# A change to a kernel

A Trainium2 kernel in raw Bass. Each change is traced through the code before it is run; then its result is given, and at the end why.

## The inputs

From the reference program:

~~~python
D_MODEL = 1024
BATCH = 1
SEQ = 1024
DEPTH = 1
BRANCH_WIDTH = D_MODEL // 2
N_BRANCHES = 3
GM_CHUNK = 128
GM_GROUPS = 8
GM_GROUP_DIM = BRANCH_WIDTH // GM_GROUPS
DN_HEADS = 4
DN_HEAD_DIM = BRANCH_WIDTH // DN_HEADS
DN_CHUNK = 64
CONV_WIDTH = 4
SB_HEADS = 8
SB_HEAD_DIM = BRANCH_WIDTH // SB_HEADS
SB_BLOCK = 128
D_FF = 4 * D_MODEL
NORM_EPS = 1e-6
PROJ_SIZES = (BRANCH_WIDTH, BRANCH_WIDTH, BRANCH_WIDTH, BRANCH_WIDTH, BRANCH_WIDTH, BRANCH_WIDTH, DN_HEADS, DN_HEADS, BRANCH_WIDTH, BRANCH_WIDTH, BRANCH_WIDTH, N_BRANCHES * D_MODEL)
P_IN = 9 * BRANCH_WIDTH + 2 * DN_HEADS + N_BRANCHES * D_MODEL
kernel_name = "hybrid_gated_gmlp_deltanet_stickbreaking"
_drawn_inputs = setup_inputs
def setup_inputs(seed: int = 0) -> dict:
    key = jax.random.key(seed)
    ks = jax.random.split(key, 16)
    f32 = jnp.float32
    nrm = lambda k, shp: jax.random.normal(k, shp, f32)
    x = nrm(ks[0], (BATCH, SEQ, D_MODEL))
    norm_g = 1.0 + 0.05 * nrm(ks[1], (DEPTH, 4, D_MODEL))
    w_in = nrm(ks[2], (DEPTH, D_MODEL, P_IN)) * D_MODEL ** -0.5
    b_in = 0.01 * nrm(ks[3], (DEPTH, P_IN))
    sgu_ln_g = 1.0 + 0.05 * nrm(ks[4], (DEPTH, BRANCH_WIDTH))
    sgu_ln_b = 0.01 * nrm(ks[5], (DEPTH, BRANCH_WIDTH))
    w_spatial = nrm(ks[6], (DEPTH, GM_GROUPS, GM_CHUNK, GM_CHUNK)) * GM_CHUNK ** -0.5
    b_spatial = 1.0 + 0.05 * nrm(ks[7], (DEPTH, GM_GROUPS, GM_CHUNK))
    conv_w = nrm(ks[8], (DEPTH, CONV_WIDTH, 3 * BRANCH_WIDTH)) * CONV_WIDTH ** -0.5
    a_log = jnp.log(jax.random.uniform(ks[9], (DEPTH, DN_HEADS), f32, 1.0, 16.0))
    dt = jnp.exp(jax.random.uniform(ks[10], (DEPTH, DN_HEADS), f32, float(np.log(1e-3)), float(np.log(1e-1))))
    dt_bias = dt + jnp.log(-jnp.expm1(-dt))
    dn_norm_g = 1.0 + 0.05 * nrm(ks[11], (DEPTH, DN_HEAD_DIM))
    w_branch = nrm(ks[12], (DEPTH, N_BRANCHES, BRANCH_WIDTH, D_MODEL)) * BRANCH_WIDTH ** -0.5
    w_out = nrm(ks[13], (DEPTH, D_MODEL, D_MODEL)) * D_MODEL ** -0.5
    w_ff1 = nrm(ks[14], (DEPTH, D_MODEL, D_FF)) * D_MODEL ** -0.5
    w_ff2 = nrm(ks[15], (DEPTH, D_FF, D_MODEL)) * D_FF ** -0.5
    return {"x": x, "norm_g": norm_g, "w_in": w_in, "b_in": b_in,
            "sgu_ln_g": sgu_ln_g, "sgu_ln_b": sgu_ln_b, "w_spatial": w_spatial, "b_spatial": b_spatial,
            "conv_w": conv_w, "a_log": a_log, "dt_bias": dt_bias, "dn_norm_g": dn_norm_g,
            "w_branch": w_branch, "w_out": w_out, "w_ff1": w_ff1, "w_ff2": w_ff2}
def setup_inputs(seed=0):
    import zlib
    import numpy as np
    out = dict(_drawn_inputs(seed))
    spreads = {}
    factors = {'b_in': 4.605, 'sgu_ln_g': 4.056, 'sgu_ln_b': 8.0, 'b_spatial': 2.834, 'dn_norm_g': 2.815}
    for name, (base, spread) in spreads.items():
        noise = np.random.default_rng([zlib.crc32(name.encode()), seed]).standard_normal(out[name].shape)
        drawn = base * np.exp(spread * noise) if base else spread * noise
        out[name] = jnp.asarray(drawn.astype(out[name].dtype))
    for name, factor in factors.items():
        out[name] = (out[name] * factor).astype(out[name].dtype)
    return out
~~~

## The kernel

This version passes the check below. Parts that the changes do not touch are left out, as marked.

~~~python
import concourse.bass as bass
from concourse import mybir
from contextlib import ExitStack
import numpy as np
P = 128
D = 1024
S = 1024
KT = D // P
HALF = 512
BW = 512
EPS = 1e-6
NCH = S // P
# ... lines 13 to 45 left out
def hybrid_decoder_layer(nc, xT, w_stream, w_bd, w_spT, cols_in, consts_in, outT):
# ... lines 47 to 56 left out
    top = ExitStack()
    scope = [top]
    def sb(name, shape, dt=f32):
        return scope[0].enter_context(nc.sbuf_tensor(name, shape, dt))
    def sem(name):
        return top.enter_context(nc.semaphore(name))
    with top:
# ... lines 64 to 66 left out
        ones = sb("ones", [P, P])
# ... lines 68 to 79 left out
        early = ExitStack()
        early.__enter__()
        scope[0] = early
        stage = [sb(f"stage{s}", [P, S]) for s in range(2)]
        rstd0 = sb("rstd0", [P, S])
        scope[0] = ExitStack()
        with scope[0]:
            x_sb = sb("x_sb", [P, KT, S])
        scope[0] = ExitStack()
        with scope[0]:
# ... lines 90 to 101 left out
        scope[0] = ExitStack()
        with scope[0]:
# ... lines 104 to 112 left out
            d_kb = sb("d_kb", [P, NCH, P])
# ... lines 114 to 116 left out
            d_T = sb("d_T", [P, NCH, P])
            d_wt = sb("d_wt", [P, NCH, P])
            d_r = [sb(f"d_r{s}", [P, S]) for s in range(2)]
            d_tail = sb("d_tail", [P, NCH])
# ... lines 121 to 130 stand in the diff
            a_q, a_k = [sb("a_q0", [P, S])], [sb("a_k0", [P, S])]
            a_vT = sb("a_vT", [P, S])
            a_v = sb("a_v", [P, NCH, P])
            a_b = [sb(f"a_b{s}", [P, HALF]) for s in range(4)]
# ... lines 135 to 143 left out
        scope[0] = ExitStack()
        with scope[0]:
# ... lines 146 to 163 left out
        scope[0] = ExitStack()
        with scope[0]:
# ... lines 166 to 172 left out
        outer = ExitStack()
        with outer:
            scope[0] = outer
# ... lines 176 to 180 left out
            scope[0] = ExitStack()
            with scope[0]:
                x_fin = sb("x_fin", [P, KT, S])
            scope[0] = ExitStack()
            with scope[0]:
# ... lines 186 to 190 left out
            scope[0] = ExitStack()
            with scope[0]:
# ... lines 193 to 195 left out
            scope[0] = ExitStack()
            with scope[0]:
# ... lines 198 to 201 left out
        scope[0] = top
        def bank(name):
            return top.enter_context(nc.psum_tensor(name, [P, HALF], f32))
# ... lines 205 to 208 left out
        d_bank = [bank("dn0"), bank("dn1")]
# ... lines 210 to 223 left out
        x_hi, x_lo, x_sq, x_sum = sem("x_hi"), sem("x_lo"), sem("x_sq"), sem("x_sum")
        x_ss, x_ln, x_root = sem("x_ss"), sem("x_ln"), sem("x_root")
        ht_sum, ht_ready, ht_hi, ht_lo = sem("ht_sum"), sem("ht_ready"), sem("ht_hi"), sem("ht_lo")
        x_in = [sem(f"x_in{r}") for r in range(8)]
        gw_load, gu_load = sem("gw_load"), sem("gu_load")
# ... lines 229 to 234 stand in the diff
        dn_dve, dn_out = sem("dn_dve"), sem("dn_out")
        dn_eg, dn_min = sem("dn_eg"), sem("dn_min")
        dn_tt, dn_b = ([sem(f"{n}{g}") for g in range(2)] for n in ("dn_tt", "dn_b"))
# ... lines 238 to 294 left out
        def split_hi(act, n, s, free=False):
# ... lines 296 to 298 left out
            nc.scalar.activation(w_hi[s][:], w_raw[s][:].rearrange("p (k c) -> p k c", k=KT), ACT.Copy).then_inc(hi_ready[s], 1)
        def split_lo(dve, n, s):
            dve.wait_ge(hi_ready[s], n + 1)
            nc.vector.tensor_tensor(w_lo[s][:], w_raw[s][:].rearrange("p (k c) -> p k c", k=KT),
                                    w_hi[s][:].bitcast(f32), ALU.subtract).then_inc(lo_ready[s], 1)
        def first_piece(t, part):
            return t[:, HALF * part:HALF * part + HALF].rearrange("p (k c) -> p k c", c=P)
        def first_hi(act, s, part):
            act.wait_ge((first_raw, raw_loaded)[part][s], 16)
            nc.scalar.activation(fw_hi[s][:, 4 * part:4 * part + 4, :], first_piece(f_raw[s], part), ACT.Copy).then_inc(
                hi_ready[s] if part else first_up, 1)
        def first_lo(dve, s, part):
            dve.wait_ge(*((hi_ready[s], 1) if part else (first_up, s + 1)))
            k = slice(4 * part, 4 * part + 4)
            nc.vector.tensor_tensor(fw_lo[s][:, k, :], first_piece(f_raw[s], part), fw_hi[s][:, k, :].bitcast(f32),
                                    ALU.subtract).then_inc(lo_ready[s] if part else first_low, 1)
# ... lines 315 to 323 left out
        def product_half(pe, n, s, hf, a_hi, a_lo, fills, ready=None):
# ... lines 325 to 348 left out
        def take_projection(act, n, s, hf, func, shift=0):
# ... lines 350 to 379 left out
        def split_y1_hi(act, k):
            act.wait_ge(y1_ld[k // 2], 16)
            nc.scalar.activation(y1_hi[:, k, :], y1_lo[:, k, :].bitcast(f32), ACT.Copy).then_inc(y1_hr, 1)
        def split_y1_lo(dve, k):
            dve.wait_ge(y1_hr, k + 1)
            nc.vector.tensor_tensor(y1_lo[:, k, :], y1_lo[:, k, :].bitcast(f32), y1_hi[:, k, :].bitcast(f32), ALU.subtract).then_inc(y_lr[0], 1)
        def split_ya_hi(act, k):
            act.wait_ge(g_out, k + 1)
            nc.scalar.activation(ya_hi[:, k, :], g_y[k % 2][:], ACT.Copy).then_inc(ya_hr, 1)
        def split_ya_lo(dve, k):
            dve.wait_ge(ya_hr, k + 1)
            nc.vector.tensor_tensor(ya_lo[:, k, :], g_y[k % 2][:], ya_hi[:, k, :].bitcast(f32), ALU.subtract).then_inc(y_lr[1], 1)
        def split_yc_hi(act, k):
            act.wait_ge(yc_ld[k], 16)
            nc.scalar.activation(yc_hi[:, k, :], yc_lo[:, k, :].bitcast(f32), ACT.Copy).then_inc(yc_hr, 1)
        def split_yc_lo(dve, k):
            dve.wait_ge(yc_hr, k + 1)
            nc.vector.tensor_tensor(yc_lo[:, k, :], yc_lo[:, k, :].bitcast(f32), yc_hi[:, k, :].bitcast(f32), ALU.subtract).then_inc(y_lr[2], 1)
# ... lines 398 to 458 left out
        DN_STAGES = ["gram", "qk", "kT", "vT", "t0"]
# ... lines 460 to 462 left out
        NDS = len(DN_STAGES)
        DN_USES = NDS + 3
# ... lines 465 to 468 left out
        DN_FUNCS = (ACT.Identity, ACT.Gelu, ACT.Identity) * 4
        DN_PRO = [11, 2, 6]
        DN_HEAD = [2, 3, 1, 2, 1, 2, 1, 5] + [0, 2.72] * (NDS - 5) + [0, 1.5] + [1.2] * (2 * NCH) + [5]
# ... lines 472 to 477 stand in the diff
        AT_SLOTS = [0.0, 4.0, 0.0, 6.0]
        for X in range(4 * NBK):
            near = [block_of(v % NBK)[3] / HALF for v in range(X, X + LEAD + 1) if v < 4 * NBK]
# ... lines 481 to 504 left out
        def quarter(p, lower):
            a = act_lo if lower else act_hi
            if p in (5, 7, 4):
                return (q_lo if lower else q_hi)[(5, 7, 4).index(p)][:]
# ... lines 509 to 547 left out
        def weight_slot(c, lower):
            j = c % 4
            return (w_lo if lower else w_hi)[j // 2][:, 4 * (j % 2):4 * (j % 2) + 4, :]
# ... lines 551 to 559 left out
        def cell(p, kq, lower):
            if p in (2, 6, 4):
                return ((q_lo if lower else q_hi)[kq] if kq < 3 else (y_lo if lower else y_hi))[:]
            a = act_lo if lower else act_hi
            return a[:, 4 * (kq % 2):4 * (kq % 2) + 4, half_of(kq // 2)]
# ... lines 565 to 602 left out
        def half_of(hf):
            return slice(HALF * hf, HALF * hf + HALF)
        def half_pass(n0):
            return [(b, n0 + b // 2, b % 2) for b in range(8)]
        def half_product(pe, n, s, hf, a_hi, a_lo, fills, ready=None):
# ... lines 608 to 617 left out
        def total_of(pe, hf, squares, added, total):
            pe.wait_ge(*added)
            nc.tensor.matmul(d_bank[hf][:], ones[:], squares[:, half_of(hf)], start=True, stop=True).then_inc(total, 1)
        def inverse_norm(act, hf, out, total, ln, root):
            act.wait_ge(total, hf + 1)
            nc.scalar.activation(out[:, half_of(hf)], d_bank[hf][:], ACT.Ln, scale=1.0 / D, bias=eps).then_inc(ln, 1)
            act.wait_ge(ln, hf + 1)
            nc.scalar.activation(out[:, half_of(hf)], out[:, half_of(hf)], ACT.Exp, scale=-0.5).then_inc(root, 1)
        block = top.enter_context(nc.Block())
        @block.sync
        def _(sp):
# ... lines 629 to 675 left out
            def store_y(i, T):
                sp.wait_ge(av_read, 2 + 8 * i + (4 if T else 8))
                sp.dma_start(yT[8 + i, :, half_of(T)], a_y[:, half_of(T)]).then_inc(y_stored[T], 16)
# ... lines 679 to 713 left out
            for i in range(4):
                for b in range(6):
                    n, s = PAIR_DN + 3 * i + b // 2, b % 2
                    load_weights(sp, n + 1, s, back=-dn_shift(n + 1))
                    if b == 4 and i < 3:
                        for g in range(2):
                            sp.wait_ge(dn_taken[g], 1 + dn_use(i, DN_STAGES.index(f"y{N_LEV - 1}")))
# ... lines 721 to 794 left out
            def store_hidden(e, row, hf):
                sp.wait_ge(f_sqr, e + 1)
                sp.dma_start(fT[row, :, half_of(hf)], f_t[e % 2][:]).then_inc(f_st[e % 2], 16)
# ... lines 798 to 815 left out
            def load_old(t):
# ... lines 817 to 822 left out
                for h, (row, hf) in enumerate(((t, 0), (t, 1), (4 + t, 0), (4 + t, 1))):
                    sp.dma_start(ring(h)[0], fT[row, :, half_of(hf)]).then_inc(old_ld, 16)
# ... lines 825 to 929 left out
            for hf in range(2):
                for k in range(KT):
# ... lines 932 to 937 left out
                    sp.dma_start(outT[k, :, half_of(hf)], mixed[:, k, half_of(hf)]).then_inc(out_st, 16)
            sp.wait_ge(out_st, 16 * 2 * KT)
        @block.scalar
        def _(act):
            exp_ln_tables()
            act.wait_ge(g_loaded, 16)
            def root0(hf):
                t = slice(HALF * hf, HALF * hf + HALF)
                act.wait_ge(x_ss, hf + 1)
                nc.scalar.activation(rstd0[:, t], d_bank[hf][:], ACT.Ln, scale=1.0 / D, bias=eps).then_inc(x_ln, 1)
                act.wait_ge(x_ln, hf + 1)
                nc.scalar.activation(rstd0[:, t], rstd0[:, t], ACT.Exp, scale=-0.5).then_inc(x_root, 1)
            for hf in range(2):
                t = slice(HALF * hf, HALF * hf + HALF)
                for k in range(KT):
# ... lines 953 to 958 left out
                    nc.scalar.activation(pre_hi[:, k, t], x_sb[:, k, t], ACT.Copy, scale=cols[:, V_NORM + k:V_NORM + k + 1]).then_inc(x_hi, 1)
# ... lines 960 to 974 left out
            nc.scalar.activation(wbd_parts[:], ident[:, None, :].broadcast_to([P, KT, P]), ACT.Copy, scale=0.0).then_inc(wbd_zero, 1)
            act.wait_ge(wbd_zero, 1)
            nc.scalar.activation(wbd_parts[:, :, 0:8], wbd[:], ACT.Copy).then_inc(small, 1)
            def normal_upper(k):
                act.wait_ge(ht_ready, k + 1)
                nc.scalar.activation(act_hi[:, k, :], h_t[k % 2][:], ACT.Copy).then_inc(ht_hi, 1)
# ... lines 981 to 1021 left out
            def take_turned(Y):
# ... lines 1023 to 1027 left out
                nc.scalar.activation(a_AT[u][X % 2][:, 0:n], d_bank[u][:, 0:n], ACT.Copy).then_inc(at_read, 1)
            for X in range(-LEAD, 4 * NBK + 1):
# ... lines 1030 to 1032 left out
                if X % NBK == 0 and X < 4 * NBK:
                    i = X // NBK
                    for hf in range(2):
                        act.wait_ge(at_vt, 2 * i + hf + 1)
                        act.wait_ge(av_done, 1 + X)
                        nc.scalar.activation(a_v[:, 4 * hf:4 * hf + 4, :], d_bank[hf][:].rearrange("p (n c) -> p n c", c=P),
                                             ACT.Copy).then_inc(at_v, 1)
# ... lines 1040 to 1043 left out
                        take_turned(2 * X + u)
                act_beside(act, b)
                act_beside(act, b)
            end_phase(act, 2)
# ... lines 1048 to 1059 stand in the diff
                    nc.scalar.activation(out[:, HALF * g:HALF * g + HALF], d_bank[g][:], ACT.Ln, scale=scale, bias=eps).then_inc(dn_taken[g], 1)
                for g in range(2):
                    act.wait_ge(dn_taken[g], 1 + use)
                nc.scalar.activation(out, out, ACT.Exp, scale=-0.5).then_inc(done, 1)
            def root_of(h, j):
                inverse_root(d_r[j][:], dn_use(h - 1, NDS + j) if h else 1 + j, 1.0, dn_root)
            def decay(h):
                act.wait_ge(dn_min, h + 1)
                nc.scalar.activation(d_dt[:], d_dt[:], ACT.Exp).then_inc(dn_eg, 1)
                if h:
                    act.wait_ge(dn_q, 2 * h)
# ... lines 1071 to 1078 stand in the diff
            beside()
            root_of(0, 1)
            decay(0)
            tail(0)
            beside()
            for i in range(4):
                nxt = i < 3
                for x, name in enumerate(DN_STAGES):
                    for g in range(2):
                        c = slice(4 * g, 4 * g + 4)
                        p3 = d_bank[g][:].rearrange("p (n c) -> p n c", c=P)
                        if name[0] in "xt" or name == "w":
                            if name == "t0" and i:
                                act.wait_ge(dn_yst, 1 + 16 * i)
                            act.wait_ge(dn_prod[g], dn_use(i, x))
                            dst = d_T if name == "t0" else d_TT if name[0] == "t" else d_wt
                            if name[0] == "x":
                                nc.scalar.activation(d_X[:, c, 0:64], d_bank[g][:, 0:256].rearrange("p (n c) -> p n c", c=64),
                                                     ACT.Copy).then_inc(dn_taken[g], 1)
                            else:
                                nc.scalar.activation(dst[:, c, :], p3, ACT.Copy, scale=-1.0 if name == "w" else 1.0).then_inc(dn_taken[g], 1)
                        beside()
                for n in range(NCH):
# ... lines 1102 to 1113 left out
                            tail(i + 1)
                    if n == 2:
                        exp_ln_tables()
                    beside()
# ... lines 1118 to 1126 stand in the diff
            end_phase(act, 3)
            b8 = Beside(PAIR_SG, SG_SLOTS, (ACT.Identity,) * 4)
            act_beside(act, b8)
            for b in range(4):
# ... lines 1131 to 1136 left out
            for hf in range(2):
                act.wait_ge(g_total, 2 + hf + 1)
                nc.scalar.activation(g_rstd[:, HALF * hf:HALF * hf + HALF], d_bank[hf][:], ACT.Ln, scale=1.0 / BW, bias=eps).then_inc(g_ln, 1)
# ... lines 1140 to 1142 left out
            for b in range(4):
                for hf in range(2):
# ... lines 1145 to 1147 left out
                    nc.scalar.activation(g_vt[:, 4 * hf:4 * hf + 4, :], z_bank[hf][:].rearrange("p (n c) -> p n c", c=P), ACT.Copy).then_inc(g_vtr, 1)
# ... lines 1149 to 1157 left out
            for i in range(2):
                for q in range(6):
# ... lines 1160 to 1170 left out
                    if q % 3 == 2:
                        for dd in range(2):
# ... lines 1173 to 1175 left out
                            nc.scalar.activation(tile_of(act_hi, d), m_acc[:, dd, :], ACT.Copy).then_inc(mh_ready, 1)
            exp_ln_tables()
            def take_x1(hf, k):
                t = half_of(hf)
# ... lines 1180 to 1184 left out
                nc.scalar.activation(act_hi[:, k, t], mixed[:, k, t], ACT.Copy, scale=cols[:, V_NORM + 16 + k:V_NORM + 17 + k]).then_inc(c_hi, 1)
                act.dma_start(x1T[k, :, t], mixed[:, k, t]).then_inc(x1_st[hf], 16)
            for hf in range(2):
                t = half_of(hf)
                for b, n, s in half_pass(PAIR_OUT + 4 * hf):
                    fill = FILLS_OUT + n - PAIR_OUT
                    act.wait_ge(blk_done[s], n + 1)
                    nc.scalar.activation(mixed[:, b, t], g_bank[s][:], ACT.Copy).then_inc(bank_read[s], 1)
# ... lines 1193 to 1208 left out
            def scaled_x1(k):
                nc.scalar.activation(mixed[:, k, :], mixed[:, k, :], ACT.Copy, scale=cols[:, V_NORM + 16 + k:V_NORM + 17 + k]).then_inc(t_scl, 1)
            def sum_upper(kk, p):
                act.wait_ge(t_sum, TSUM0 + 4 * kk + 4)
                k, t = (kk, half_of(0)) if p == 5 else (kk, half_of(1)) if p == 7 else (kk + 4, half_of(0)) if p == 4 else (kk + 4, half_of(1))
                nc.scalar.activation(quarter(p, 0)[:, kk, :], mixed[:, k, t], ACT.Copy).then_inc(t_hi, 1)
            def later_upper(m, p):
# ... lines 1216 to 1221 left out
                nc.scalar.activation(hi[:, k:k + 4, :], s_t[{5: 0, 7: 1, 6: 2, 3: 0}[p]][:, 0:HALF].rearrange("p (k c) -> p k c", c=P), ACT.Copy).then_inc(st_hi, 1)
            def fourth_upper(m):
                act.wait_ge(raw_loaded[1], 16 * (PAIR_ST + m) + 16)
                act.wait_ge(*((st_mm, MM[m - 1, 4]) if m else (blk_done[1], PAIR_ST)))
                nc.scalar.activation(w_hi[1][:, 4:8, :], w_raw[1][:, HALF:2 * HALF].rearrange("p (k c) -> p k c", c=P), ACT.Copy).then_inc(hi_ready[1], 1)
            def first_upper(m):
                act.wait_ge(raw_loaded[0], 16 * (PAIR_ST + m) + 16)
                act.wait_ge(*((st_mm, MM[m - 1, 2]) if m else (blk_done[0], PAIR_ST)))
                nc.scalar.activation(w_hi[0][:], w_raw[0][:].rearrange("p (k c) -> p k c", k=KT), ACT.Copy).then_inc(hi_ready[0], 1)
            def copy_product(m, p):
# ... lines 1232 to 1234 left out
                nc.scalar.activation({1: p_first, 6: p_second, 7: p_third}[p], z_bank[m % 2][:], ACT.Copy).then_inc(st_copy, 1)
            def quarter_upper(u):
# ... lines 1237 to 1248 left out
                nc.scalar.activation(cell(p, j // 4, 0)[:, j % 4, :], at, ACT.Copy).then_inc(f_hr, 1)
            def chunk_upper(c):
# ... lines 1251 to 1256 left out
                nc.scalar.activation(weight_slot(c, 0), weight_source(c).rearrange("p (k c) -> p k c", c=P), ACT.Copy).then_inc(c_up, 1)
# ... lines 1258 to 1338 left out
            for c in range(N_CH):
                if c and CH[c - 1][2] == 3 and CH[c - 1][0] in (1, 5, 4):
# ... lines 1341 to 1352 left out
                    nc.scalar.activation(mixed_half(b, hf), chunk_bank(p, np_)[:], ACT.Copy).then_inc(ev_a, 1)
# ... lines 1354 to 1366 left out
            for k in range(N_PE_END):
                act.wait_ge(end_sum, ESUM0 + k + 1)
                nc.scalar.activation(mixed[:, k, half_of(1)], end_bank(k)[:], ACT.Copy).then_inc(end_out, 1)
        @block.tensor
        def _(pe):
# ... lines 1372 to 1374 left out
            def sum0_product(hf):
                t = slice(HALF * hf, HALF * hf + HALF)
                pe.wait_ge(x_sum, 7 * hf + 7)
                nc.tensor.matmul(d_bank[hf][:], ones[:], sum0[:, t], start=True, stop=True).then_inc(x_ss, 1)
            first_banks = (g_bank, z_bank)
            for hf in range(2):
                pe.wait_ge(bank_read[hf], 1)
                t = slice(HALF * hf, HALF * hf + HALF)
                for k in range(KT):
                    for s in range(2):
# ... lines 1385 to 1389 left out
                        if s == 0:
                            pe.wait_ge(x_hi, KT * hf + k + 1)
                        o = first_banks[s][hf][:]
                        nc.tensor.matmul(o, fw_hi[s][:, k, :], pre_hi[:, k, t], start=(k == 0), stop=False)
                        if first and s == 0:
                            for n in range(4):
                                nc.tensor.matmul(c_bank[:, 0:P], ones[:], ones[:], start=True, stop=True)
                        if s == 0:
                            pe.wait_ge(x_lo, KT * hf + k + 1)
# ... lines 1399 to 1452 left out
            def turn_values(i):
                pe.wait_ge(vT_loaded, 16 * i + 16)
                pe.wait_ge(at_read, 1 + NST * i)
                for hf in range(2):
                    for n in range(4):
                        last = nc.tensor.transpose(d_bank[hf][:, P * n:P * n + P], a_vT[:, P * (4 * hf + n):P * (4 * hf + n) + P], ident)
                    last.then_inc(at_vt, 1)
            def turn(Y):
# ... lines 1461 to 1467 left out
                for m in range(n // P):
                    last = nc.tensor.transpose(d_bank[u][:, P * m:P * m + P], a_A[Y % 4][:, P * m:P * m + P], ident)
# ... lines 1470 to 1493 left out
                pe_beside(pe, b)
            leave_phase(pe)
            b = Beside(PAIR_DN, DN_SLOTS, DN_FUNCS)
            def beside():
# ... lines 1498 to 1511 stand in the diff
                    for g in range(2):
                        pe.wait_ge(dn_taken[g], dn_use(i, x))
                        if name == "gram":
# ... lines 1515 to 1523 left out
                        for m in range(4):
                            n = 4 * g + m
                            o = d_bank[g][:, P * m:P * m + P]
# ... lines 1527 to 1536 left out
                            elif name[0] == "x":
                                last = nc.tensor.matmul(d_bank[g][:, 64 * m:64 * m + 64], d_B[:, n, :], low_columns(d_T[:, n, :], int(name[1:])),
                                                        start=True, stop=True)
                            elif name == f"y{N_LEV - 1}":
                                last = nc.tensor.matmul(d_bank[g][0:64, 64 * m:64 * m + 64], d_X[:, n, 0:64], d_TT[:, n, 64:P], start=True, stop=True)
                            elif name[0] == "y":
                                last = nc.tensor.matmul(d_bank[g][:, 64 * m:64 * m + 64], d_TT[:, n, :], d_X[:, n, 0:64], start=True, stop=True)
                            else:
                                last = nc.tensor.matmul(o, d_kb[:, n, :], d_TT[:, n, :], start=True, stop=True)
                        last.then_inc(dn_prod[g], 1)
                        beside()
                for n in range(NCH):
                    o = (z_bank[1] if n < 4 else c_bank)[:, P * (n % 4):P * (n % 4) + P]
                    if n == 1:
                        pe.wait_ge(dn_q, 2 * i + 2)
                        for g in range(2):
                            pe.wait_ge(dn_taken[g], 1 + dn_use(i, NDS - 1))
# ... lines 1554 to 1562 left out
                    last = nc.tensor.matmul(o, d_vn[:], d_qk[:, n, :], start=(n == 0), stop=True)
                    if n < NCH - 1:
                        last = nc.tensor.matmul(z_bank[0][:, P:2 * P], d_kt[:, n, :], d_vn[:], start=True, stop=True)
# ... lines 1566 to 1581 stand in the diff
            def channel_sums(of):
                for hf in range(2):
                    nc.tensor.matmul(d_bank[hf][:], ones[:], of[:, HALF * hf:HALF * hf + HALF], start=True, stop=True).then_inc(g_total, 1)
            pe.wait_ge(g_added, 3)
# ... lines 1586 to 1592 left out
            for b in range(4):
# ... lines 1594 to 1605 left out
                for hf in range(2):
                    for m in range(4):
                        for e in range(2):
                            last = nc.tensor.matmul(d_bank[hf][64 * e:64 * e + 64, P * m:P * m + P],
# ... lines 1610 to 1710 left out
            nc.tensor.matmul(d_bank[1][:], ones[:], n_sq[1][:], start=False, stop=True).then_inc(e_total, 1)
            for k in range(1, N_PE_END):
                bring_x1(k)
            for k in range(N_PE_END):
                pe.wait_ge(e_scaled, KT + k + 1)
                nc.tensor.matmul(end_bank(k)[:], ident, mixed[:, k, half_of(1)], start=False, stop=True).then_inc(end_sum, 1)
        @block.vector
        def _(dve):
            for hf in range(2):
                t = slice(HALF * hf, HALF * hf + HALF)
                for k in range(KT):
                    if hf == 0 and k in (0, 2, 3):
                        first_lo(dve, max(0, k - 2), 1 if k else 0)
                    dve.wait_ge(x_hi, KT * hf + k + 1)
                    dve.wait_ge(x_sq, KT * hf + k + 1)
                    nc.vector.scalar_tensor_tensor(pre_lo[:, k, t], x_sb[:, k, t], cols[:, V_NORM + k:V_NORM + k + 1], pre_hi[:, k, t].bitcast(f32),
                                                   ALU.mult, ALU.subtract).then_inc(x_lo, 1)
# ... lines 1728 to 1750 left out
            nc.vector.tensor_tensor(wbd_parts[:, :, 8:16], wbd[:], wbd_parts[:, :, 0:8].bitcast(f32), ALU.subtract).then_inc(small, 1)
            def normal_lower(k):
                dve.wait_ge(ht_hi, k + 1)
                nc.vector.tensor_tensor(act_lo[:, k, :], h_t[k % 2][:], act_hi[:, k, :].bitcast(f32), ALU.subtract).then_inc(ht_lo, 1)
# ... lines 1755 to 1762 left out
            dve.wait_ge(x_lo, 2 * KT)
# ... lines 1764 to 1805 left out
            nc.vector.tensor_tensor(a_past[:], lo_incl, ident, ALU.subtract).then_inc(masks_set, 1)
# ... lines 1807 to 1871 left out
            end_phase(dve, 2)
            for j in range(2):
                dve.wait_ge(dn_silu, j + 1)
                if j:
# ... lines 1876 to 1881 stand in the diff
            def per_row(t, h, c):
                return t[:, h, c][:, :, None].broadcast_to([P, c.stop - c.start, P])
            def mask(m, n=4):
                return m[:, None, :].broadcast_to([P, n, P])
# ... lines 1886 to 1890 left out
            def differences(h):
                dve.wait_ge(dn_rows, 32 * h + 32)
                chained(nc.vector.tensor_tensor(d_dt[:], d_gB[:], per_row(bd_gc, h, slice(0, NCH)), ALU.subtract))
# ... lines 1894 to 1896 left out
            def scale_k(h):
                dve.wait_ge(dn_root, 2 * h + 2)
                nc.vector.scalar_tensor_tensor(d_x[1][:], d_x[1][:], 1.0, d_r[1][:], ALU.mult, ALU.mult).then_inc(dn_ks, 1)
            def scale_q(h):
                if h:
                    dve.wait_ge(dn_scan_mm, 16 * h)
                nc.vector.scalar_tensor_tensor(d_q[:], d_x[0][:], P ** -0.5, d_r[0][:], ALU.mult, ALU.mult).then_inc(dn_qs, 1)
# ... lines 1904 to 1929 left out
            for i in range(4):
                nxt = i < 3
                for x, name in enumerate(DN_STAGES):
                    for g in range(2):
                        c = slice(4 * g, 4 * g + 4)
                        p3 = d_bank[g][:].rearrange("p (n c) -> p n c", c=P)
                        if name in ("gram", "qk", "kT", "vT") or name[0] == "y":
                            dve.wait_ge(dn_prod[g], dn_use(i, x))
# ... lines 1938 to 1943 left out
                        elif name == "kT":
                            nc.vector.tensor_tensor(d_kb[:, c, :], p3, per_row(bd_egc, i, c), ALU.mult)
                            nc.vector.tensor_tensor(d_kt[:, c, :], p3, d_tail[:, c, None].broadcast_to([P, 4, P]), ALU.mult).then_inc(dn_taken[g], 1)
                        elif name == "vT":
                            nc.vector.tensor_tensor(d_vb[:, c, :], p3, per_row(bd_beta, i, c), ALU.mult).then_inc(dn_taken[g], 1)
                            dve.wait_ge(dn_taken[g], 1 + dn_use(i, 0))
                            chained(nc.vector.tensor_tensor(d_TT[:, c, :], d_at[:, c, :], mask(consts[:, C_LEV, :]), ALU.mult))
                            nc.vector.scalar_tensor_tensor(d_TT[:, c, :], d_TT[:, c, :], -1.0, mask(ident), ALU.mult, ALU.add).then_inc(dn_tt[g], 1)
                        if name[0] == "y":
                            lev = int(name[1:])
                            if lev == N_LEV - 1:
                                o = d_TT[0:64, c, 64:P]
                                nc.vector.tensor_tensor(o, o, d_bank[g][0:64, 0:256].rearrange("p (n c) -> p n c", c=64), ALU.subtract).then_inc(dn_taken[g], 1)
                            else:
                                o = low_columns(whole(d_T, c), lev)
                                nc.vector.tensor_tensor(o, o, d_bank[g][:, 0:256].rearrange("p (q i) -> p q i", i=2 ** lev), ALU.subtract).then_inc(dn_taken[g], 1)
# ... lines 1960 to 1963 left out
                for n in range(NCH):
# ... lines 1965 to 1972 left out
                            nc.vector.scalar_tensor_tensor(d_S[:], d_S[:], d_last[:, n:n + 1], z_bank[0][:, P:2 * P],
                                                           ALU.mult, ALU.add).then_inc(dn_scan_ev, 1)
                    if nxt:
                        if n == 0:
# ... lines 1977 to 1990 stand in the diff
                    strict_part(i + 1)
            finish_head(3)
            end_phase(dve, 3)
# ... lines 1994 to 2001 left out
            for hf in range(2):
                dve.wait_ge(g_total, hf + 1)
                nc.vector.tensor_scalar(g_mean[:, HALF * hf:HALF * hf + HALF], d_bank[hf][:], 1.0 / BW, None, ALU.mult).then_inc(g_means, 1)
            dve.wait_ge(g_means, 2)
            dve.wait_ge(dn_yst, 1 + 64)
            def less_mean(b):
                nc.vector.tensor_tensor(g_v[:, b, :], g_v[:, b, :], g_mean[:], ALU.subtract).then_inc(g_less, 1)
# ... lines 2009 to 2032 left out
            for b in range(4):
# ... lines 2034 to 2041 left out
                for hf in range(2):
# ... lines 2043 to 2045 left out
                    nc.vector.tensor_tensor(y[:, t].rearrange("p (n c) -> p n c", c=P), d_bank[hf][:].rearrange("p (n c) -> p n c", c=P),
# ... lines 2047 to 2052 left out
            for i in range(2):
                for q in range(6):
# ... lines 2055 to 2077 left out
                    if q % 3 == 2:
                        for dd in range(2):
                            d = 4 * i + 2 * (q // 3) + dd
                            dve.wait_ge(mh_ready, d + 1)
                            nc.vector.tensor_tensor(tile_of(act_lo, d), m_acc[:, dd, :], tile_of(act_hi, d).bitcast(f32), ALU.subtract).then_inc(ml_ready, 1)
# ... lines 2083 to 2085 left out
            def scale_out(hf, k):
                if k == 0:
                    dve.wait_ge(o_root, hf + 1)
                nc.vector.scalar_tensor_tensor(mixed[:, k, half_of(hf)], mixed[:, k, half_of(hf)], cols[:, V_NORM + 8 + k:V_NORM + 9 + k],
                                               root_out[:, half_of(hf)], ALU.mult, ALU.mult).then_inc(c_scaled, 1)
            def add_x(hf, k):
                dve.wait_ge(c_scaled, KT * hf + k + 1)
                dve.wait_ge(x_ld[4 * hf + k // 2], 32)
                nc.vector.tensor_tensor(mixed[:, k, half_of(hf)], mixed[:, k, half_of(hf)], x_fin[:, k, half_of(hf)], ALU.add).then_inc(x1_ready, 1)
            def split_x1(hf, k):
                t = half_of(hf)
# ... lines 2097 to 2101 left out
                nc.vector.scalar_tensor_tensor(act_lo[:, k, t], mixed[:, k, t], cols[:, V_NORM + 16 + k:V_NORM + 17 + k], act_hi[:, k, t].bitcast(f32),
                                               ALU.mult, ALU.subtract).then_inc(c_lo, 1)
# ... lines 2104 to 2120 left out
            def ff_root(e, hf):
                if e >= 2:
                    dve.wait_ge(f_st[e % 2], FST0[e % 2] + 16 * (e // 2))
                nc.vector.scalar_tensor_tensor(f_t[e % 2][:], g_bank[e % 2][:], 0.0, root_x1[:, half_of(hf)], ALU.max, ALU.mult).then_inc(bank_read[e % 2], 1)
            def sums_x1(kk):
# ... lines 2126 to 2128 left out
                nc.vector.tensor_tensor(a, c, a, ALU.subtract).then_inc(t_sum, 1)
                nc.vector.tensor_tensor(c, e, c, ALU.subtract).then_inc(t_sum, 1)
                dve.wait_ge(t_sum, TSUM0 + 4 * kk + 1)
                nc.vector.tensor_tensor(e, e, a, ALU.subtract).then_inc(t_sum, 1)
                dve.wait_ge(t_sum, TSUM0 + 4 * kk + 3)
                nc.vector.tensor_tensor(d, d, e, ALU.subtract).then_inc(t_sum, 1)
            def sum_lower(kk, p):
                dve.wait_ge(t_hi, THI0 + (12 + kk + 1 if p == 6 else 3 * kk + (5, 7, 4).index(p) + 1))
                k, t = (kk, half_of(0)) if p == 5 else (kk, half_of(1)) if p == 7 else (kk + 4, half_of(0)) if p == 4 else (kk + 4, half_of(1))
                nc.vector.tensor_tensor(quarter(p, 1)[:, kk, :], mixed[:, k, t], quarter(p, 0)[:, kk, :].bitcast(f32), ALU.subtract).then_inc(t_lo, 1)
            def weights_sum(m, p):
# ... lines 2140 to 2146 left out
                elif p == 7:
                    nc.vector.tensor_tensor(s_t[1][:], one[:, 0:HALF], two[:, 0:HALF], ALU.subtract).then_inc(st_sum, 1)
                elif p == 6:
                    dve.wait_ge(st_sum, SUM0 + 4 * m + 1)
                    nc.vector.tensor_tensor(s_t[2][:, 0:HALF], s_t[0][:], one[:, 0:HALF], ALU.subtract).then_inc(st_sum, 1)
                else:
                    dve.wait_ge(st_lo, LO0 + 4 * m + LATER[5])
                    dve.wait_ge(st_sum, SUM0 + 4 * m + 3)
                    nc.vector.tensor_tensor(s_t[0][:], one[:, HALF:2 * HALF], s_t[2][:, 0:HALF], ALU.subtract).then_inc(st_sum, 1)
            def later_lower(m, p):
# ... lines 2157 to 2159 left out
                nc.vector.tensor_tensor(lo[:, k:k + 4, :], s_t[{5: 0, 7: 1, 6: 2, 3: 0}[p]][:, 0:HALF].rearrange("p (k c) -> p k c", c=P),
                                        hi[:, k:k + 4, :].bitcast(f32), ALU.subtract).then_inc(st_lo, 1)
            def fourth_lower(m):
                dve.wait_ge(hi_ready[1], PAIR_ST + m + 1)
                nc.vector.tensor_tensor(w_lo[1][:, 4:8, :], w_raw[1][:, HALF:2 * HALF].rearrange("p (k c) -> p k c", c=P),
                                        w_hi[1][:, 4:8, :].bitcast(f32), ALU.subtract).then_inc(lo_ready[1], 1)
            def hidden(m, c):
# ... lines 2167 to 2185 left out
                nc.vector.scalar_tensor_tensor(f, whole, 0.0, root_x1[:, half_of(int(c[1]) - 1)], ALU.max, ALU.mult).then_inc(st_f, 1)
            def hidden_sum(m, c):
# ... lines 2188 to 2193 left out
                nc.vector.tensor_tensor(place(m, c), place(m, one), place(m, two), ALU.subtract).then_inc(h_sum, 1)
            def old_sums(t, half):
                f11, f12, f21, f22 = (ring(h)[0] for h in range(4))
                if half == 0:
                    dve.wait_ge(old_ld, OLD0 + 64 * (t + 1))
                    nc.vector.tensor_tensor(f11, f12, f11, ALU.subtract).then_inc(old_sum, 1)
                    dve.wait_ge(old_sum, OLDSUM0 + 4 * t + 1)
                    nc.vector.tensor_tensor(f12, f22, f12, ALU.subtract).then_inc(old_sum, 1)
                else:
                    dve.wait_ge(old_sum, OLDSUM0 + 4 * t + 2)
                    nc.vector.tensor_tensor(f22, f22, f11, ALU.subtract).then_inc(old_sum, 1)
                    dve.wait_ge(old_sum, OLDSUM0 + 4 * t + 3)
                    nc.vector.tensor_tensor(f21, f21, f22, ALU.subtract).then_inc(old_sum, 1)
            def quarter_lower(u):
# ... lines 2208 to 2210 left out
                nc.vector.tensor_tensor(cell(p, j // 4, 1)[:, j % 4, :], at, cell(p, j // 4, 0)[:, j % 4, :].bitcast(f32), ALU.subtract).then_inc(f_lr, 1)
            def chunk_lower(c):
# ... lines 2213 to 2215 left out
                nc.vector.tensor_tensor(weight_slot(c, 1), weight_source(c).rearrange("p (k c) -> p k c", c=P), weight_slot(c, 0).bitcast(f32),
                                        ALU.subtract).then_inc(c_low, 1)
            def chunk_sum(c):
# ... lines 2219 to 2240 left out
                if p == 6:
                    dve.wait_ge(st_sum, SUM_OF[CI[5, np_, kq]])
                    nc.vector.tensor_tensor(temp(c), temp(CI[5, np_, kq]), one, ALU.subtract).then_inc(st_sum, 1)
# ... lines 2244 to 2456 left out
~~~

## The check

Each version is built for the chip and then run in the instruction-level simulator with its race detector on. The run must end, and the outputs must be finite and agree with the reference within bounds. A version can fail by a data race, a semaphore race, a deadlock, NaN or inf, wrong values, a read of memory that it has not written, or a refusal by the build. The simulator fills memory that was never written with NaN and refuses most reads of bytes that still belong to an earlier tile. The race detector takes semaphore waits and drains, with what follows from them, as order. Queue order serves between TensorE's matmuls and transposes, except in the row-tile case below; on another engine it does not order a compute instruction's write after an earlier compute instruction's read, whatever the distance. It also counts as data races, when nothing orders them, two engines on one PSUM bank and 32-partition quadrant, reads included; two matmuls from different row tiles of one tiling mode into one bank and quadrant; and two Pool instructions in which different Q7 cores both read or both write the same 16 partitions, the cores being counted from each operand's start partition. A wait on an engine's compute instruction covers its earlier compute instructions. Most reads of SBUF or PSUM bytes last written under another tensor's name are refused, padding included.

## Change 1, to the kernel above

~~~diff
--- before.py
+++ after.py
@@ -121,10 +121,23 @@
             d_last = sb("d_last", [P, NCH])
             d_S = sb("d_S", [P, P])
             d_vn = sb("d_vn", [P, P])
-            sb("kept_attention", [P, 1944])
+            d_unit = sb("d_unit", [P, P], f32r)
+            sb("kept_attention", [P, 1816])
             d_in = [sb(f"d_in{s}", [P, 3 + S]) for s in range(3)]
             d_x.append(sb("d_x2", [P, S]))
         d_X, d_B = d_gB, d_bB
+        scope[0] = ExitStack()
+        with scope[0]:
+            sb("kept_before_eg", [P, 6 * S])
+            eg_up = sb("eg_up", [P, S], f32r)
+            sb("kept_dt", [P, S])
+            at_up = sb("at_up", [P, S], f32r)
+            sb("kept_qk", [P, S])
+            kb_parts = sb("kb_parts", [P, S], f32r)
+            sb("kept_behind_kb", [P, 5 * S])
+            r_low = [sb(f"r_low{s}", [P, S], f32r) for s in range(2)]
+        d_up = [at_up[:], eg_up[:]]
+        d_osq = d_kb[:].rearrange("p n c -> p (n c)")
         d_o = d_T[:].rearrange("p n c -> p (n c)")
         scope[0] = ExitStack()
         with scope[0]:
@@ -229,6 +242,7 @@
         small = sem("small")
         bd_mm, wbd_zero, bdT_ready = sem("bd_mm"), sem("wbd_zero"), sem("bdT_ready")
         dn_loaded, dn_conv, dn_silu, dn_sq = sem("dn_loaded"), sem("dn_conv"), sem("dn_silu"), sem("dn_sq")
+        dn_up, DUP0, dn_low, DLOW0 = x_hi, 16, x_lo, 16
         dn_zsilu, dn_osq, dn_ks, dn_qs = (sem(n) for n in ("dn_zsilu", "dn_osq", "dn_ks", "dn_qs"))
         dn_prod = [sem(f"dn_prod{g}") for g in range(2)]
         dn_taken = [sem(f"dn_taken{g}") for g in range(2)]
@@ -472,6 +486,10 @@
         DN_SLOTS = DN_PRO + DN_HEAD * 4
         def dn_use(i, x):
             return 2 + DN_USES * i + x + 1
+        def low_count(h, j):
+            return DLOW0 + 4 * h + j + 1 - (2 if h else 0)
+        def out_count(h, hf):
+            return DLOW0 + 2 + 4 * h + (2 if h < 3 else 0) + hf + 1
         def o_use(i):
             return dn_use(i, NDS + 2 if i < 3 else NDS)
         SG_SLOTS = [26, 8, 8, 8] + [9.75] * 8
@@ -1048,12 +1066,19 @@
             b = Beside(PAIR_DN, DN_SLOTS, DN_FUNCS)
             def beside():
                 act_beside(act, b)
+            def square_upper(h, j):
+                act.wait_ge(dn_sq, 2 * h + j + 1)
+                nc.scalar.activation(d_up[j], d_r[j][:], ACT.Copy).then_inc(dn_up, 1)
+            def output_upper(h, hf):
+                act.wait_ge(dn_osq, 2 * h + hf + 1)
+                nc.scalar.activation(kb_parts[:, half_of(1 - hf)], d_osq[:, half_of(hf)], ACT.Copy).then_inc(dn_up, 1)
             def silu(h, j):
                 act.wait_ge(dn_conv, 12 * h + 4 * j + 4)
                 nc.scalar.activation(d_x[j][:], d_x[j][:], ACT.Silu).then_inc(dn_silu, 1)
                 if j < 2 and h:
                     act.wait_ge(dn_silu, 3 * h + j + 1)
                     nc.scalar.activation(d_r[j][:], d_x[j][:], ACT.Square).then_inc(dn_sq, 1)
+                    square_upper(h, j)
             def inverse_root(out, use, scale, done):
                 for g in range(2):
                     act.wait_ge(dn_prod[g], use)
@@ -1071,8 +1096,11 @@
                 nc.scalar.activation(d_eg[:], d_gB[:], ACT.Exp).then_inc(dn_eg, 1)
             def tail(h):
                 nc.scalar.activation(d_tail[:], d_tail[:], ACT.Exp).then_inc(dn_eg, 1)
+            nc.scalar.activation(d_unit[:], ones[:], ACT.Copy).then_inc(dn_up, 1)
             for j in range(3):
                 silu(0, j)
+            for j in range(2):
+                square_upper(0, j)
             exp_ln_tables()
             beside()
             root_of(0, 0)
@@ -1118,9 +1146,12 @@
                     if n == 3:
                         act.wait_ge(dn_scan_mm, 16 * i + 8)
                         nc.scalar.activation(d_kb[:, 0:4, :].rearrange("p n c -> p (n c)"), z_bank[1][:], ACT.Square).then_inc(dn_osq, 1)
+                        output_upper(i, 0)
                         nc.scalar.activation(d_o[:, 0:HALF], z_bank[1][:], ACT.Copy)
                 act.wait_ge(dn_scan_mm, 16 * i + 16)
+                act.wait_ge(dn_prod[0], o_use(i))
                 nc.scalar.activation(d_kb[:, 4:8, :].rearrange("p n c -> p (n c)"), c_bank[:], ACT.Square).then_inc(dn_osq, 1)
+                output_upper(i, 1)
                 nc.scalar.activation(d_o[:, HALF:S], c_bank[:], ACT.Copy)
                 beside()
                 inverse_root(d_wt[:].rearrange("p n c -> p (n c)"), o_use(i), 1.0 / P, dn_oroot)
@@ -1498,14 +1529,15 @@
                 pe_beside(pe, b)
             def chunk(t, n):
                 return t[:, P * n:P * n + P]
-            def squares_sum(g, sq, use):
+            def squares_sum(g, upper, lower, use):
                 pe.wait_ge(dn_taken[g], use)
-                nc.tensor.matmul(d_bank[g][:], ones[:], sq[:, HALF * g:HALF * g + HALF], start=True, stop=True).then_inc(dn_prod[g], 1)
+                nc.tensor.matmul(d_bank[g][:], d_unit[:], upper, start=True, stop=False)
+                nc.tensor.matmul(d_bank[g][:], d_unit[:], lower, start=False, stop=True).then_inc(dn_prod[g], 1)
             for j in range(2):
                 beside()
-                pe.wait_ge(dn_sq, j + 1)
+                pe.wait_ge(dn_low, DLOW0 + j + 1)
                 for g in range(2):
-                    squares_sum(g, d_r[j], 1 + j)
+                    squares_sum(g, d_up[j][:, half_of(g)], r_low[j][:, half_of(g)], 1 + j)
             beside()
             for i in range(4):
                 for x, name in enumerate(DN_STAGES):
@@ -1566,16 +1598,16 @@
                     last.then_inc(dn_scan_mm, 1)
                     if n in (2, 4) and i < 3:
                         j = n // 2 - 1
-                        pe.wait_ge(dn_sq, 2 * i + 2 + j + 1)
+                        pe.wait_ge(dn_low, low_count(i + 1, j))
                         for g in range(2):
-                            squares_sum(g, d_r[j], dn_use(i, NDS + j))
+                            squares_sum(g, d_up[j][:, half_of(g)], r_low[j][:, half_of(g)], dn_use(i, NDS + j))
                     if n == 6:
-                        pe.wait_ge(dn_osq, 2 * i + 1)
-                        squares_sum(0, d_kb[:].rearrange("p n c -> p (n c)"), o_use(i))
+                        pe.wait_ge(dn_low, out_count(i, 0))
+                        squares_sum(0, kb_parts[:, half_of(1)], kb_parts[:, half_of(0)], o_use(i))
                     beside()
                 beside()
-                pe.wait_ge(dn_osq, 2 * i + 2)
-                squares_sum(1, d_kb[:].rearrange("p n c -> p (n c)"), o_use(i))
+                pe.wait_ge(dn_low, out_count(i, 1))
+                squares_sum(1, kb_parts[:, half_of(0)], kb_parts[:, half_of(1)], o_use(i))
             leave_phase(pe)
             b8 = Beside(PAIR_SG, SG_SLOTS, (ACT.Identity,) * 4)
             pe_beside(pe, b8)
@@ -1876,6 +1908,15 @@
                     for T in range(2):
                         dve.wait_ge(y_stored[T], 1 + 16 * 4)
                 nc.vector.tensor_tensor(d_r[j][:], d_x[j][:], d_x[j][:], ALU.mult).then_inc(dn_sq, 1)
+            def square_lower(h, j):
+                dve.wait_ge(dn_up, DUP0 + 1 + low_count(h, j) - DLOW0)
+                nc.vector.tensor_tensor(r_low[j][:], d_r[j][:], d_up[j].bitcast(f32), ALU.subtract).then_inc(dn_low, 1)
+            def output_lower(h, hf):
+                dve.wait_ge(dn_up, DUP0 + 1 + out_count(h, hf) - DLOW0)
+                t = d_osq[:, half_of(hf)]
+                nc.vector.tensor_tensor(kb_parts[:, half_of(hf)], t, kb_parts[:, half_of(1 - hf)].bitcast(f32), ALU.subtract).then_inc(dn_low, 1)
+            for j in range(2):
+                square_lower(0, j)
             b = Beside(PAIR_DN, DN_SLOTS, DN_FUNCS)
             def beside():
                 dve_beside(dve, b, lag=4)
@@ -1977,14 +2018,20 @@
                             differences(i + 1)
                         if n == 1:
                             limited(i + 1)
+                            square_lower(i + 1, 0)
+                        if n == 2:
+                            square_lower(i + 1, 1)
                         if n == 5:
                             scale_k(i + 1)
                         if n == 6:
                             decay_part(i + 1)
                         if n == 7:
                             decay_beta(i + 1)
+                    if n == 4:
+                        output_lower(i, 0)
                     beside()
                     beside()
+                output_lower(i, 1)
                 beside()
                 if nxt:
                     scale_q(i + 1)
~~~

### Trace

1. Hunks in order.
- Allocation: `d_unit` (128 f32r columns) goes behind `d_vn`, and `kept_attention` shrinks from 1944 to 1816. A new scope from the same base lays `eg_up`, `at_up`, `kb_parts` and `r_low` over existing bytes.
- Semaphores: `dn_up` is `x_hi` with base 16, `dn_low` is `x_lo` with base 16.
- Counts: `low_count`, `out_count`.
- Scalar: `square_upper`, `output_upper`, the `d_unit` copy, and a new wait on `dn_prod[0]`.
- Tensor: `squares_sum` becomes two f32r matmuls in `d_bank[g]`, gated by `dn_low`.

2. Space. 1944 - 1816 = 128 columns, exactly `d_unit`. The tensors behind (`d_in`, `d_x2`) keep their addresses. The overlay reaches 6+1+1+1+1+1+5+2 = 18 S, no further than the end of `d_r[1]` if the names fit. No growth.

3. Do the overlays land where meant? From `d_kb` the printed order is three left-out lines, `d_T`, `d_wt`, then `d_r`. Three [P, NCH, P] tensors there (`d_kt`, `d_vb`, `d_TT` are used that way) give `kept_behind_kb` = 5 S. Then `kb_parts` is `d_kb` and `r_low[j]` is `d_r[j]`. `eg_up`, `kept_dt`, `at_up`, `kept_qk` name the tensors in front. Lines 104-112 are left out; the printed sizes agree with these names.

4. Names under aliasing. `square_lower` reads `d_r[j]` under its own name and writes `r_low[j]` in place; the tensor engine then reads it as `r_low`. `inverse_root` rewrites all of `d_r[j]` before `scale_k`. For the output, `d_osq` half 0 is read as `d_kb`, the upper part goes into `kb_parts` half 1 and the lower replaces half 0. No read is under a stale name. The next head's `kT` stage rewrites both halves of `d_kb`.

5. Counts on `dn_up`. The first phase leaves `x_hi` at 2*8 = 16. `d_unit` makes 17, the head-0 squares 18 and 19. `low_count(0,0)` = 17, so `square_lower(0,0)` waits for 16+1+1 = 18; the next waits for 19. Head 1: low counts 19, 20 and waits 20, 21. `out_count(0,0)` = 16+2+0+2+1 = 21, wait 22; then 22, wait 23. Head 2 low is 23, 24; `out_count(1,0)` = 25. Last: head 3 low is 27, 28; `out_count(2,·)` = 29, 30; `out_count(3,·)` = 31, 32. The sequence has no gap.

6. Does issue order match the counts? Vector: (i+1,0) at n=1, (i+1,1) at n=2, output 0 at n=4, output 1 after the loop. Scalar: both squares must precede `output_upper(i,0)` at n=3. The silu calls are in left-out lines 1102-1113, but `exp_ln_tables()` at n=2 switches away from silu, so they come before it. The order matches.

7. Can the reused semaphores be met by other increments? Earlier waits on `x_hi` and `x_lo` reach 16 at most, and `dve.wait_ge(x_lo, 2 * KT)` stands long before. Each has one incrementing engine in both uses. No clear is printed. This closes.

8. Is `d_unit` written before the tensor engine reads it? The first matmul waits `dn_low` 17; vector raised that after `dn_up` 18, which covers scalar's increment 17. It is a full [P,P] copy of ones, exact in f32r. All operands of both matmuls are f32r, and start/stop form one group per bank.

9. Does vector's in-place lower write race with scalar? `square_upper` waits `dn_sq` 2h+j+1 (1, 2 from vector; 3, 4 from scalar), and vector waits for the upper copy. The tensor engine reads both, `dn_prod` follows, and `inverse_root` waits it before writing `d_r`. Ordered.

10. `at_up` and `eg_up` against their real owners. Scalar writes `d_eg` in `decay`, after `root_of(·,1)` for head 0, which waited for the tensor engine's reads. For later heads the calls are left out. Vector's `scale_k` at n=5 waits `dn_root` 2h+2, hence both sums, before `decay_part` at n=6 and `decay_beta` at n=7. Could `square_upper(i+1,1)` overwrite `d_eg` while head i's q scaling still reads it? `decay` guarded that with `dn_q` 2h. The silu copy has no such wait of its own; the site of the `dn_q` increment is left out. Scalar has by then taken the `w` stage, after vector's last y stage, which orders the read if it stands in the stages. No printed line contradicts this.

11. Output half trade. At n=3 scalar now also writes half 1 of `d_kb`. The printed reader is the `w` matmul `d_kb[:, n, :]`; scalar waited `dn_prod[g]` for it when copying `w`, so the write is ordered. After the scan, squares overwrite half 1, which holds the first upper part. The added `act.wait_ge(dn_prod[0], o_use(i))` covers the tensor reads of both halves and, through `dn_low`, vector's. Then `kb_parts` half 0 takes the second upper part and half 1 the lower, as `squares_sum(1, ...)` reads them.

12. Cycles? Vector at n=4 waits for scalar's n=3, which needs `dn_scan_mm` 16i+8, the tensor engine's n=3. The tensor engine at n=6 waits for vector's n=4. Scalar's new `dn_prod[0]` wait needs the n=6 sum, whose `dn_taken[0]` comes from `root_of(i+1,1)`, earlier on scalar. For i=3 it needs only the `w` take. At the start scalar waits `dn_conv` 12 in `silu(0,2)` before the upper copies while vector waits for them; the convolution lines are left out, and none stands in the printed stretch after `end_phase(dve, 2)`. `d_x2` and `d_in` lie behind `kept_attention`, consistent with that work being done during attention. No cycle appears.

13. Is `d_unit` free of attention's bytes? It sits at columns 18704-18831, formerly in `kept_attention`, and scalar writes it directly after `end_phase(act, 2)`. Vector waits `y_stored` before writing `d_r[1]`, because the stores still read `a_y`. If `a_y` reached past 18 S + 272, the copy would race with a DMA. The place of `a_y` is left out (lines 135-143). A full-S tensor beginning at 17 S would end at 18432, short of `d_unit`. This stays open, with no printed line showing overlap.

14. Weighing. Counts, halves, names and legality close. The riskiest new access among the traced ones is the reuse of `d_kb` halves, closed by `act.wait_ge(dn_prod[0], o_use(i))`. The leftover doubt is a data race at `d_unit` or `eg_up`, resting only on unseen lines. The forecast is a pass.

Verdict before the run: it passes the check (chance of passing: 70 in 100).

### Result

The version passed the check. It also gave the right result on a Trainium2 chip.

## Why change 1 passed

A near version read memory that it had not written, or went out of bounds:

~~~text
RuntimeError: Attempt to read data for sbuf tensor d_kb (id: 55) accessed memory that's potentially conflicting with
  - kb_parts (line 60, 
~~~

From that version to this one:

~~~diff
--- before.py
+++ after.py
@@ -122,8 +122,8 @@
             d_S = sb("d_S", [P, P])
             d_vn = sb("d_vn", [P, P])
-            sb("kept_attention", [P, 1944])
+            d_unit = sb("d_unit", [P, P], f32r)
+            sb("kept_attention", [P, 1816])
             d_in = [sb(f"d_in{s}", [P, 3 + S]) for s in range(3)]
             d_x.append(sb("d_x2", [P, S]))
-            d_unit = sb("d_unit", [P, P], f32r)
         d_X, d_B = d_gB, d_bB
         scope[0] = ExitStack()
@@ -1915,5 +1915,5 @@
                 dve.wait_ge(dn_up, DUP0 + 1 + out_count(h, hf) - DLOW0)
                 t = d_osq[:, half_of(hf)]
-                nc.vector.tensor_tensor(kb_parts[:, half_of(hf)], t, d_osq[:, half_of(1 - hf)], ALU.subtract).then_inc(dn_low, 1)
+                nc.vector.tensor_tensor(kb_parts[:, half_of(hf)], t, kb_parts[:, half_of(1 - hf)].bitcast(f32), ALU.subtract).then_inc(dn_low, 1)
             for j in range(2):
                 square_lower(0, j)
~~~

The riskiest place is the byte sharing between `d_kb` and `kb_parts`. `output_upper(i, 0)` reads the squares in half 0 as `d_osq` and writes their rounded upper part into half 1 as `kb_parts`. `output_lower` must read half 1 under the name that wrote it. It does: the subtrahend is `kb_parts[:, half_of(1 - hf)].bitcast(f32)`, and the minuend `t` is the half that scalar wrote as `d_kb`.

The near version took the subtrahend as `d_osq[:, half_of(1 - hf)]`, a view of `d_kb`, over bytes last written as `kb_parts`. Its message names exactly that pair: a read for `d_kb` "potentially conflicting with" `kb_parts`. The deciding rule is the check's: most reads of SBUF or PSUM bytes last written under another tensor's name are refused, and this one was. The value would be the same bytes, so that is a checker matter; the near version on a chip is not run.

The other difference moves `d_unit` from behind `d_x2` to behind `d_vn`. The message does not concern it.

Timing holds too: `act.wait_ge(dn_prod[0], o_use(i))` stands before the second squares overwrite half 1, and is met only after both tensor reads and, through `dn_low`, vector's read.

The trace in hindsight. The forecast was right. Step 4 decided it: the upper part is in `kb_parts`, and no read uses a stale name. It did not quote the subtrahend that the near version had wrong. Step 14 rightly ranked the reuse of the `d_kb` halves as the riskiest traced access, but closed it with the `dn_prod[0]` wait, which settles the order and not the names. Recounted: 16, 17, 18, 19 on `dn_up`; lows 19, 20, outputs 21, 22; last outputs 31, 32; 18 S in the overlay; `d_unit` at 18704 to 18831. Steps 3, 6, 10, 12 and 13 rested partly on left-out lines. The pass settles, for the simulator, the doubts about `eg_up` and `d_unit`; the chip run shows only a right result.

To carry over. When a change lays a second tensor name over live bytes and trades halves between the names, check every read, each subtrahend included, against the name of the last write to those bytes.
